# A change to a kernel

A Trainium2 kernel in raw Bass. Each change is traced through the code before it is run; then its result is given, and at the end why.

## The inputs

From the reference program:

~~~python
D_MODEL = 1024
BATCH = 1
SEQ = 512
DEPTH = 2
GRID_W = 64
CTX_LEN = 256
N_MIXERS = 4
MIX_CONV = 0
MIX_POOL = 1
MIX_MLA = 2
MIX_CHUNK = 3
BRANCH = D_MODEL
EPS = 1e-6
CONV_WIDTH = 31
POOL_WINDOWS = (2, 4, 8, 16)
POOL_GROUP = BRANCH // len(POOL_WINDOWS)
MLA_HEADS = D_MODEL // 128
MLA_NOPE = 128
MLA_ROPE = 64
MLA_V = 128
MLA_Q_RANK = 3 * D_MODEL // 8
MLA_KV_RANK = D_MODEL // 4
MLA_KVC = MLA_KV_RANK + MLA_ROPE
MLA_SCALE = (MLA_NOPE + MLA_ROPE) ** -0.5
ROPE_THETA = 10000.0
Q_BLOCK = 128
CHUNK = 128
CHUNK_GROUPS = 8
CHUNK_GC = BRANCH // CHUNK_GROUPS
N_MIXERS_2 = 2
FOURIER_GROUPS = 4
FOURIER_GROUP_DIM = D_MODEL // FOURIER_GROUPS
RET_HEADS = 4
RET_QK_DIM = D_MODEL // RET_HEADS
RET_V_DIM = 2 * RET_QK_DIM
RET_CHUNK = 128
ROPE_BASE = 10000.0
D_FF = -(-8 * D_MODEL // (3 * 256)) * 256
_drawn_inputs = setup_inputs
def setup_inputs(seed=0):
    out = dict(first_inputs(seed))
    for name, value in second_inputs(seed + 1).items():
        if name != "x":
            out[name + "_2"] = value
    return out
def setup_inputs(seed=0):
    import zlib
    import numpy as np
    out = dict(_drawn_inputs(seed))
    spreads = {}
    factors = {'norm_g': 3.66,
     'b_mod': 6.531,
     'cv_db': 8.0,
     'cv_ln_g': 8.0,
     'cv_ln_b': 24.666,
     'pl_scale': 6.11,
     'b_ada_2': 3.622,
     'norm_mix_g_2': 56.96,
     'norm_ffn_g_2': 7.585,
     'final_norm_g_2': 7.746,
     'b_ada_final_2': 4.284}
    for name, (base, spread) in spreads.items():
        noise = np.random.default_rng([zlib.crc32(name.encode()), seed]).standard_normal(out[name].shape)
        drawn = base * np.exp(spread * noise) if base else spread * noise
        out[name] = jnp.asarray(drawn.astype(out[name].dtype))
    for name, factor in factors.items():
        out[name] = (out[name] * factor).astype(out[name].dtype)
    return out
~~~

## The kernel

This version passes the check below. Parts that the changes do not touch are left out, as marked.

~~~python
from contextlib import ExitStack
import numpy as np
import concourse.bass as bass
from concourse import mybir
F32 = mybir.dt.float32
F32R = mybir.dt.float32r
ALU = mybir.AluOpType
ACT = mybir.ActivationFunctionType
P = 128
T = 512
D = 1024
DC = D // P
EPS = 1e-6
TAPS = 31
HALO = TAPS // 2
ROW = T + 2 * HALO
WINDOWS = (2, 4, 8, 16)
PAD = WINDOWS[-1] // 2
GROUPS = 4
GD = D // GROUPS
HEADS = 4
DK = D // HEADS
DV = 2 * DK
FF = -(-8 * D // (3 * 256)) * 256
FC = FF // P
PARTS = (8, 8, FC - 16)
SLOTS = 4
UNIT = 1024
MOD_COLS = 20 * DC
MOD_GROUPS = MOD_COLS // 4
MOD_1 = 12
V_C = 0
V_BIAS = V_C + 2 * DC
V_GAIN = V_BIAS + MOD_COLS
V_DW = V_GAIN + 7 * DC
V_DB = V_DW + TAPS * DC
V_LNG = V_DB + DC
V_LNB = V_LNG + DC
V_POOL = V_LNB + DC
V_COLS = V_POOL + DC
DVE_CHUNKS = ((0,), (2, 3), (4, 5), (6, 7))
PE_TAPS = 16
ACT_TAPS = 13
BUSY = {"std": 1, "norm": 2, "conv": 6, "squares": 3, "layer norm": 4, "first norm": 4}
SHIFT = [3 * DC * n for n in range(7)]
G_START = 4
FIRST_PLACES = 10
BY_VECTOR = 2
def due(j, first):
    upto = lambda j: 0 if j < first else min(j + 1, 2 * (j - first + 1))
    return range(upto(j - 1), upto(j))
def sums_before(m):
    return max(m - 1, 1)
def starts(parts):
    at, found = 0, {}
    for name, n in parts:
        found[name] = at
        at += n
    return found, at
def head_order(of):
    out = []
    for h in range(HEADS):
        out += [of("qk", h), of("v", h), of("sc", h)]
        if 0 < h < HEADS - 1:
            out.append(of("ro", h - 1))
        out += [of("g", h), of("av", h)]
    return out + [of("ro", HEADS - 2), of("ro", HEADS - 1)]
def both_ffn(layer, n_in, n_out):
    return [x for p, n in enumerate(PARTS)
            for x in ((f"in{layer}{p}", n_in(n)), (f"out{layer}{p}", n_out))]
# ... lines 71 to 81 left out
UH, RH = U0["qk2"] - U0["qk1"], R0["qk2"] - R0["qk1"]
# ... lines 83 to 87 left out
ZH = Z0["q2"] - Z0["q1"]
SH = {n: i + 1 for i, n in enumerate((2,))}
RB = {n: i + 2 for i, n in enumerate(n for n in SH if n != 2)}
# ... lines 91 to 94 left out
ZRH = ZR0["q2"] - ZR0["q1"]
STATS = ["n0", "cv", "n1", "n2", "n3", "n4"] + [f"h{h}" for h in range(HEADS)] + ["n5", "n6"]
ST = {name: i for i, name in enumerate(STATS)}
AHEAD = ('n2',)
# ... lines 99 to 102 left out
SPREAD = {s: i for i, s in enumerate(s for s in STATS if s != "n2")}
H0 = {n: DC * i for i, n in enumerate((0, 1, 3, 4, 5, 6))}
TW = T // 2 + 2
TAPS_FIRST = TAPS + 1 + 4 * TAPS
TAPS_LEFT = TAPS_FIRST + 2 * (TAPS - PE_TAPS)
def build_program(nc, t):
    with ExitStack() as ctx:
        sem = lambda name: ctx.enter_context(nc.semaphore(name))
        sb = lambda name, shape, dt=F32: ctx.enter_context(nc.sbuf_tensor(name, shape, dt))
# ... lines 112 to 118 left out
        sq = sb("sq", [P, T])
        ssum = sb("ssum", [P, T])
        diag = sb("diag", [P, T])
        rb = sb("rb", [P, T])
        ident = sb("ident", [P, P])
        ones = sb("ones", [P, P])
        vec = sb("vec", [P, V_COLS])
        c_1 = sb("c_1", [P, DC])
        c_2 = sb("c_2", [P, DC])
        mraw = sb("mraw", [P, MOD_COLS])
        mtmp = sb("mtmp", [P, SLOTS])
        mod = sb("mod", [P, MOD_COLS])
        aff = sb("aff", [P, DC])
# ... lines 132 to 139 left out
        def phase(*parts, above=8 * T):
            with ExitStack() as s:
                if above:
                    s.enter_context(nc.sbuf_tensor(f"above_{parts[0][0]}", [P, above], F32))
                return [s.enter_context(nc.sbuf_tensor(n, shape, dt)) for n, shape, dt in parts]
# ... lines 145 to 173 left out
        ps = lambda name: ctx.enter_context(nc.psum_tensor(name, [P, T], F32))
# ... lines 175 to 177 left out
        c_all = ctx.enter_context(nc.psum_tensor("c_all", [P, 2 * T], F32))
# ... lines 179 to 181 left out
        x_in = [sem(f"x_in{b}") for b in range(4)]
        vec_in, cnt_in, fr_in, rot_in, mask_in, y_out = (
            sem(n) for n in ("vec_in", "cnt_in", "fr_in", "rot_in", "mask_in", "y_out"))
        hi_done = sem("hi_done")
        lo_done = sem("lo_done")
        unit_used = sem("unit_used")
        tile_done = sem("tile_done")
        left = [sem(f"left_bank{b}") for b in range(SLOTS)]
        zeroed, const_ready, c_ready = sem("zeroed"), sem("const_ready"), sem("c_ready")
        msum_step, msum_copied = sem("msum_step"), sem("msum_copied")
        c_diag_ready, c_all_done = sem("c_diag_ready"), sem("c_all_done")
        first_sum, first_mod, x_sum = sem("first_sum"), sem("first_mod"), sem("x_sum")
        rb_ready, xr_ready = sem("rb_ready"), sem("xr_ready")
        mod_step = sem("mod_step")
        sq_ready, sum_step, sq_used = sem("sq_ready"), sem("sum_step"), sem("sq_used")
        pair_sum = sem("pair_sum")
        pool_tap = sem("pool_tap")
        dg_in, pe_taps = sem("dg_in"), sem("pe_taps")
        product_ready = sem("product_ready")
        v_done = sem("v_done")
        stat_done, std_ready, rstd_ready, bc_done, mean_done, centered, scaled = (
            sem(n) for n in ("stat_done", "std_ready", "rstd_ready", "bc_done", "mean_done", "centered", "scaled"))
        m_ready, hh_ready, hl_ready = sem("m_ready"), sem("hh_ready"), sem("hl_ready")
        z_ready, zh_ready, zl_ready = sem("z_ready"), sem("zh_ready"), sem("zl_ready")
        halo_ready, y_ready, tap_done, ln_silu = sem("halo_ready"), sem("y_ready"), sem("tap_done"), sem("ln_silu")
# ... lines 207 to 212 left out
        def wait_unit(eng, name, n, i=0, per=SLOTS):
            eng.wait_ge(unit_used, per * i + (U0[name] + n + 1))
        def wait_left(eng, name, n, i=0, per=SLOTS):
            eng.wait_ge(left[n % SLOTS], (per // SLOTS) * i + ((R0[name] + n) // SLOTS + 1))
        def at(buf, i):
            return buf[:, i, :] if isinstance(i, int) else buf[:, bass.ds(i, 1), :].rearrange("p a n -> p (a n)")
        block = ctx.enter_context(nc.Block())
        @block.sync
        def _(sp):
            def four(name, a, first, width=UNIT, i=0, per_u=SLOTS, per_a=SLOTS, fresh=False):
                for s in range(SLOTS):
                    if not fresh:
                        sp.wait_ge(lo_done, per_u * i + (U0[name] + s + 1 - SLOTS))
                    src = a[bass.ds(per_a * i + (first + s), 1)].rearrange("a p n -> p (a n)")
                    sp.dma_start(w_raw[:, s, 0:width], src).then_inc(raw_in[s], 16)
            def later(name, n):
                U0[f"{name}+{n}"] = U0[name] + SLOTS * n
                return f"{name}+{n}"
            def mods(g, i=0, per=1):
                for s in range(SLOTS):
                    if isinstance(g, int) and g == G_START:
                        sp.wait_ge(first_sum, FIRST_PLACES + s + 1)
                    else:
                        sp.wait_ge(msum_step, SLOTS * per * i + (SLOTS * (g - 1 - G_START) + s + 1))
                    src = t["w_mods"][bass.ds(SLOTS * per * i + (SLOTS * g + s), 1)].rearrange("a p n -> p (a n)")
                    sp.dma_start(mods_ring[:, s, :], src).then_inc(mods_in[s], 16)
            def first_blocks(a, b):
                for n in range(a, b):
                    if n >= FIRST_PLACES:
                        sp.wait_ge(first_sum, n - FIRST_PLACES + 1)
                    sp.dma_start(first_place(n), t["w_mods"][n]).then_inc(first_in[n % FIRST_PLACES], 16)
            sp.dma_start(vec[:], t["vectors"]).then_inc(vec_in, 16)
            for b in range(4):
                sp.dma_start(x[:, 2 * b:2 * b + 2, :], t["x_t"][:, 2 * b:2 * b + 2, :]).then_inc(x_in[b], 16)
            first_blocks(0, 2 * BY_VECTOR)
            four("cv_ab", t["cv_ab"], 0, fresh=True)
            first_blocks(2 * BY_VECTOR, 2 * DC)
            mods(4)
            with sp.Fori(1, 4) as i:
                four("cv_ab", t["cv_ab"], 0, i=i)
            sp.dma_start(cv_dg[:], t["cv_dg"]).then_inc(dg_in, 16)
            mods(5)
            for b in range(2):
                four(later("cv_g", b), t["cv_g"], SLOTS * b)
            four(later("cv_out", 0), t["cv_out"], 0)
            mods(6)
            four(later("cv_out", 1), t["cv_out"], SLOTS)
            mods(7)
            mods(8)
            mods(9)
            four(later("pl_v", 0), t["pl_v"], 0)
            sp.wait_ge(zl_ready, Z0["cv"] + DC)
            sp.dma_start(pl_cnt[:], t["pl_cnt"]).then_inc(cnt_in, 16)
            sp.dma_start(fr_raw, t["dft_feature"]).then_inc(fr_in, 16)
            four(later("pl_v", 1), t["pl_v"], SLOTS)
            mods(10)
# ... lines 269 to 309 left out
            def mask_load(h):
                sp.dma_start(mask[:], t["decay"][bass.ds(h, 1)].rearrange("a p n -> p (a n)")).then_inc(mask_in, 16)
            sp.wait_ge(zl_ready, Z0["f02"] + PARTS[2])
            sp.dma_start(rot[:], t["rotary"]).then_inc(rot_in, 16)
            mask_load(0)
            four("qk0", t["ret"], 0)
            four("v0", t["ret"], 4)
            four("g0", t["ret"], 8)
            four("qk1", t["ret"], 16)
            sp.wait_ge(zl_ready, Z0["p0"] + 4)
            mask_load(1)
            four("v1", t["ret"], 20)
            with sp.Fori(0, HEADS - 2) as h:
                four("ro0", t["ret"], 12, i=h, per_u=UH, per_a=16)
                four("g1", t["ret"], 24, i=h, per_u=UH, per_a=16)
                four("qk2", t["ret"], 32, i=h, per_u=UH, per_a=16)
                sp.wait_ge(zl_ready, ZH * h + (Z0["p1"] + 4))
                mask_load(h + 2)
                four("v2", t["ret"], 36, i=h, per_u=UH, per_a=16)
# ... lines 329 to 332 left out
            for c in range(DC):
                sp.wait_ge(out_ready, c + 1)
                sp.dma_start(t["y_t"][:, c, :], x[:, c, :]).then_inc(y_out, 16)
            sp.wait_ge(y_out, 16 * DC)
        @block.gpsimd
        def _(pool):
# ... lines 339 to 347 left out
            def lo_part(u, s):
                pool.wait_ge(hi_done, u + 1)
                pool.tensor_tensor(w_lo[:, s, :], w_raw[:, s, :], w_hi[:, s, :].bitcast(F32),
                                   ALU.subtract).then_inc(lo_done, 1)
# ... lines 352 to 374 left out
            def tap(k):
                product = (sq, diag)[(k - 1) % 2]
                if k < ACT_TAPS:
                    pool.wait_ge(pool_tap, k)
                    pool.tensor_scalar(product[:], cv_y[:, ROW + k:ROW + k + T],
                                       vec[:, V_DW + DC * k + 1:V_DW + DC * k + 2], None,
                                       ALU.mult).then_inc(product_ready, 1)
                pool.wait_ge(product_ready, k)
                if k >= ACT_TAPS:
                    pool.wait_ge(pool_tap, k)
                pool.tensor_tensor(cv_acc[:, 1, :], cv_acc[:, 1, :], product[:], ALU.add).then_inc(pool_tap, 1)
            y_and_lo_parts(0, 0)
            pool.wait_ge(y_ready, 2)
            pool.tensor_scalar(cv_acc[:, 1, :], cv_y[:, ROW:ROW + T], vec[:, V_DW + 1:V_DW + 2],
                               vec[:, V_DB + 1:V_DB + 2], ALU.mult, ALU.add).then_inc(pool_tap, 1)
            for i in range(1, 4):
                y_and_lo_parts(i, 4 * i - 3)
# ... lines 392 to 412 left out
        def _(act):
            def refill(name, s, i=0, per=SLOTS):
                u = U0[name] + s + SLOTS
                if u >= N_UNITS:
                    return
                act.wait_ge(raw_in[u % SLOTS], 16 * (per // SLOTS) * i + 16 * (u // SLOTS + 1))
                act.wait_ge(unit_used, per * i + (u + 1 - SLOTS))
                act.activation(w_hi[:, u % SLOTS, :], w_raw[:, u % SLOTS, :], ACT.Copy).then_inc(hi_done, 1)
            def square(stat, c, src, i=0, per=0):
                if SS0[stat] + c:
                    act.wait_ge(sum_step, per * i + (SS0[stat] + c))
                if c == 0 and ST[stat]:
                    act.wait_ge(stat_done, i + ST[stat])
                act.activation(sq[:], src, ACT.Square).then_inc(sq_ready, 1)
            def load_table(function):
                act.activation(spare[:], eps[:], function)
            def std(stat, n):
                act.wait_ge(stat_done, stat + 1)
                act.wait_ge(const_ready, 1)
                act.activation(stdev[:], ps_stat[:, 0:4], ACT.Sqrt, bias=eps[:], scale=1.0 / n).then_inc(std_ready, 1)
            def norm(n):
                for c in range(DC):
                    act.wait_ge(m_ready, H0[n] + c + 1)
                    act.activation(h_hi[:, c, :], m_buf[:, c % 2, :], ACT.Identity,
                                   bias=mod[:, SHIFT[n] + c:SHIFT[n] + c + 1]).then_inc(hh_ready, 1)
            def hi(dst, q):
                act.activation(dst, z_buf[:, q, :], ACT.Copy).then_inc(zh_ready, 1)
            def shift_hi(n, scale):
                act.activation(sh[:, :, 0], mod[:, SHIFT[n]:SHIFT[n] + DC], ACT.Copy, scale=scale).then_inc(sh_hi, 1)
            def scaled_hi(dst, n, chunks):
                for c in chunks:
                    act.wait_ge(aff_ready, n)
                    act.activation(dst[:, c, :], x[:, c, :], ACT.Copy, scale=aff[:, c:c + 1]).then_inc(xa_hi, 1)
            def out(name, stat, ahead=None, first=0, shift=None):
                for j in range(DC):
# ... lines 448 to 456 left out
                        scaled_hi(ahead, int(stat[1]), due(j, first))
                    if name != "pl_out" or j < SLOTS:
                        refill(name, j)
            act.wait_ge(const_ready, 1)
            act.wait_ge(vec_in, 16)
            act.activation(c_2[:], vec[:, V_C + DC:V_C + 2 * DC], ACT.Silu)
            act.activation(c_1[:], vec[:, V_C:V_C + DC], ACT.Silu).then_inc(c_ready, 1)
            load_table(ACT.Sqrt)
            for c in range(DC):
                if c % 2 == 0:
                    act.wait_ge(x_in[c // 2], 16)
                if c >= 2:
                    act.wait_ge(x_sum, max(c - 2, 1))
                act.activation((sq, rb)[c % 2][:], x[:, c, :], ACT.Square).then_inc(sq_ready, 1)
            std(ST["n0"], D)
            def first_hi(u):
                act.wait_ge(raw_in[u], 16)
                act.activation(w_hi[:, u, :], w_raw[:, u, :], ACT.Copy).then_inc(hi_done, 1)
            def first_h(c):
                bias = mod[:, c:c + 1]
                if c < BY_VECTOR:
                    act.wait_ge(m_ready, c + 1)
                    act.activation(h_hi[:, c, :], m_buf[:, c % 2, :], ACT.Identity, bias=bias).then_inc(hh_ready, 1)
                    return
                m = (ps_stat, ps_bc)[c % 2]
                act.wait_ge(xr_ready, c - BY_VECTOR + 1)
                act.wait_ge(first_mod, 2 * c + 2)
                act.wait_ge(hl_ready, max(c - 1, 1))
                act.activation(m[:], cv_g[:, c, :], ACT.Identity, bias=bias, scale=aff[:, c:c + 1]).then_inc(m_ready, 1)
                act.wait_ge(m_ready, c + 1)
                act.activation(h_hi[:, c, :], m[:], ACT.Copy).then_inc(hh_ready, 1)
            first_hi(0)
            first_hi(1)
            act.wait_ge(bc_done, 1)
            act.wait_ge(x_sum, DC - 1)
            act.activation(rb[:], ps_bc[:], ACT.Copy).then_inc(rb_ready, 1)
            first_h(0)
            first_hi(2)
            first_h(1)
            first_hi(3)
            for c in range(BY_VECTOR, DC):
                first_h(c)
            def ab(i):
                for q in range(2):
                    wait_unit(act, "cv_ab", 2 * q, i)
                    if not isinstance(i, int):
                        act.wait_ge(y_ready, 2 * i + (q - 1))
                    act.activation(cv_g[:, 2 * q, :], bank[2 * q][:], ACT.Copy).then_inc(left[2 * q], 1)
                    refill("cv_ab", 2 * q, i)
                    wait_unit(act, "cv_ab", 2 * q + 1, i)
                    act.activation(cv_g[:, 2 * q + 1, :], bank[2 * q + 1][:], ACT.Sigmoid).then_inc(left[2 * q + 1], 1)
                    refill("cv_ab", 2 * q + 1, i)
            ab(0)
# ... lines 510 to 512 left out
            def products(k, n):
                for m in range(k, k + n):
                    act.wait_ge(pool_tap, sums_before(m))
                    if m == ACT_TAPS:
                        act.wait_ge(product_ready, ACT_TAPS - 1)
                    act.activation((sq, diag)[(m - 1) % 2][:], cv_y[:, ROW + m:ROW + m + T], ACT.Copy,
                                   scale=vec[:, V_DW + DC * m + 1:V_DW + DC * m + 2]).then_inc(product_ready, 1)
            def gate_tile(j):
                wait_unit(act, "cv_g", j)
                act.activation(cv_g[:, j, :], bank[j % SLOTS][:], ACT.Silu).then_inc(left[j % SLOTS], 1)
                refill("cv_g", j)
# ... lines 524 to 531 left out
            for c in range(DC):
                act.wait_ge(centered, c + 1)
                if c >= 2:
                    act.wait_ge(pair_sum, c // 2)
                act.activation((sq, ssum)[c % 2][:], cv_acc[:, c, :], ACT.Square).then_inc(sq_ready, 1)
            std(ST["cv"], D)
            load_table(ACT.Silu)
            gate_tile(SLOTS)
            gate_tile(SLOTS + 1)
            for c in range(DC + 1):
                if c in (2, 5):
                    gate_tile(SLOTS + 2 + c // 3)
                if c < DC:
                    act.wait_ge(scaled, c + 1)
                    act.activation(cv_acc[:, c, :], cv_acc[:, c, :], ACT.Silu, bias=vec[:, V_LNB + c:V_LNB + c + 1],
                                   scale=vec[:, V_LNG + c:V_LNG + c + 1]).then_inc(ln_silu, 1)
                if c:
                    act.wait_ge(z_ready, ZR0["cv"] + c)
# ... lines 550 to 582 left out
            for n in range(8):
                act.wait_ge(tile_done, n + 1)
                act.activation(ab_hi[:, n % 4, (n // 4) * T:(n // 4 + 1) * T], fr_bank[n][:], ACT.Copy,
                               scale=rstd[:, n % 4:n % 4 + 1]).then_inc(ab_ready, 1)
            for k in range(GROUPS):
                act.wait_ge(tile_done, 8 + 3 * k + 1)
# ... lines 589 to 646 left out
            def gate_silu(name, s, h=0):
                wait_unit(act, name, s, h, UH)
                act.activation(sg[:, s, :], bank[s][:], ACT.Silu).then_inc(left[s], 1)
                refill(name, s, h, UH)
            def copy_result(h, n):
                for j in range(4):
                    act.wait_ge(tile_done, 8 * h + (TD_HEAD + 8 * n + 4 + j + 1))
                    act.activation(yh[:, j, :], bank[j][:], ACT.Copy).then_inc(left[j], 1)
            def head_squares(h, n):
                for j in range(4):
                    act.wait_ge(centered, 4 * h + (DC + 4 * n + j + 1))
                    square(f"h{n}", j, yh[:, j, :], h, SS0["h1"] - SS0["h0"])
# ... lines 659 to 719 left out
        def _(v):
            steps = {"mod": 0}
            def add_bias(a, n):
                v.wait_ge(msum_copied, -(-(a + n) // 4) - G_START)
                v.tensor_tensor(mod[:, a:a + n], mraw[:, a:a + n], vec[:, V_BIAS + a:V_BIAS + a + n],
                                ALU.add).then_inc(mod_step, 1)
                steps["mod"] += 1
            def prepare(n):
                add_bias(SHIFT[n], 2 * DC)
                v.wait_ge(mod_step, steps["mod"])
                v.scalar_tensor_tensor(aff[:], mod[:, SHIFT[n] + DC:SHIFT[n] + 2 * DC], 1.0,
                                       vec[:, V_GAIN + n * DC:V_GAIN + (n + 1) * DC], ALU.add,
                                       ALU.mult).then_inc(aff_ready, 1)
            def gate(n, j):
                c = SHIFT[n] + 2 * DC + j
                return mod[:, c:c + 1]
            def add_square(stat, c, i=0, per=0, per_sq=0):
                v.wait_ge(sq_ready, per_sq * i + (SQ0[stat] + c + 1))
                if SS0[stat] + c:
                    v.wait_ge(sum_step, per * i + (SS0[stat] + c))
                so_far = ps_stat if stat in AHEAD else ssum
                if c == 0:
                    v.tensor_copy(so_far[:], sq[:]).then_inc(sum_step, 1)
                else:
                    v.tensor_tensor((so_far if c < DC - 1 else ssum)[:], so_far[:], sq[:],
                                    ALU.add).then_inc(sum_step, 1)
            def shift_lo(n, scale):
                v.wait_ge(aff_ready, n)
                v.wait_ge(sh_hi, SH[n])
                v.scalar_tensor_tensor(sh[:, :, 1], mod[:, SHIFT[n]:SHIFT[n] + DC], scale, sh[:, :, 0].bitcast(F32),
                                       ALU.mult, ALU.subtract).then_inc(sh_lo, 1)
            def scaled_lo(dst_hi, dst_lo, stat, chunks):
                for c in chunks:
                    v.wait_ge(xa_hi, XA0[stat] + c + 1)
                    v.scalar_tensor_tensor(dst_lo[:, c, :], x[:, c, :], aff[:, c:c + 1], dst_hi[:, c, :].bitcast(F32),
                                           ALU.mult, ALU.subtract).then_inc(xa_lo, 1)
            def inverse(stat):
                v.wait_ge(std_ready, stat + 1)
                v.reciprocal(rstd[:], stdev[:]).then_inc(rstd_ready, 1)
            def norm(n, stat, lo=True):
                if STATS[stat] not in AHEAD:
                    prepare(n)
# ... lines 762 to 776 left out
            def sum_mods(g, i=0):
                sum_blocks(g, range(SLOTS), i)
                end_mods(g, i)
            def sum_blocks(g, blocks, i=0):
                if g > G_START:
                    v.wait_ge(msum_copied, i + (g - G_START))
                for s in blocks:
                    v.wait_ge(mods_in[s], 16 * i + 16 * (g - G_START + 1))
                    v.tensor_tensor_reduce(out=mods_ring[:, s, :], in0=mods_ring[:, s, :], in1=c_all[:], scale=1.0,
                                           scalar=0.0, op0=ALU.mult, op1=ALU.add,
                                           accum_out=mtmp[:, s:s + 1]).then_inc(msum_step, 1)
            def end_mods(g, i=0):
                v.wait_ge(msum_step, SLOTS * i + SLOTS * (g - G_START + 1))
                dst = mraw[:, 4 * g:4 * g + 4] if isinstance(i, int) else mraw[:, bass.ds(4 * i + 4 * g, 4)]
                v.tensor_copy(dst, mtmp[:]).then_inc(msum_copied, 1)
            def c_diagonal(column):
                for k in range(DC):
                    v.tensor_scalar(c_diag[:, k * P:(k + 1) * P], ident[:], column(k), None,
                                    ALU.mult).then_inc(c_diag_ready, 1)
            def z_free(z, i=0, per=0):
                if not isinstance(i, int) or per * i + z >= 2:
                    v.wait_ge(zl_ready, per * i + (z - 1))
            def lo(dst, hi, z, q, i=0, per=0):
                v.wait_ge(zh_ready, per * i + (z + 1))
                v.tensor_tensor(dst, z_buf[:, q, :], hi, ALU.subtract).then_inc(zl_ready, 1)
            def out(name, n, stat, per_unit=1, g=None, upto=2, ahead=None, first=0, shift=None):
                for j in range(DC):
# ... lines 804 to 808 left out
                    v.scalar_tensor_tensor(x[:, j, :], bank[j % SLOTS][:], gate(n, j), x[:, j, :],
                                           ALU.mult, ALU.add).then_inc(left[j % SLOTS], 1)
                    if stat is not None and j < (DC if ahead else DC - 1):
                        add_square(stat, j)
                    if ahead is not None:
                        if j == first and shift:
                            shift_lo(int(stat[1]), shift)
                        scaled_lo(*ahead, stat, due(j, first))
            def first_sums(c):
                for n in (2 * c, 2 * c + 1):
                    col = DC * (n % 2) + n // 2
                    v.wait_ge(first_in[n % FIRST_PLACES], 16 * (n // FIRST_PLACES + 1))
                    v.tensor_tensor_reduce(out=first_place(n), in0=first_place(n), in1=c_all[:], scale=1.0, scalar=0.0,
                                           op0=ALU.mult, op1=ALU.add,
                                           accum_out=mraw[:, col:col + 1]).then_inc(first_sum, 1)
            def first_mods(c):
                two = lambda b, a: b[:, a + c:a + c + DC + 1:DC]
                v.wait_ge(first_sum, 2 * c + 2)
                v.tensor_tensor(two(mod, 0), two(mraw, 0), two(vec, V_BIAS), ALU.add).then_inc(first_mod, 1)
                v.wait_ge(first_mod, 2 * c + 1)
                v.scalar_tensor_tensor(aff[:, c:c + 1], mod[:, DC + c:DC + c + 1], 1.0,
                                       vec[:, V_GAIN + c:V_GAIN + c + 1], ALU.add, ALU.mult).then_inc(first_mod, 1)
            def first_m(c):
                v.wait_ge(first_mod, 2 * c + 2)
                v.scalar_tensor_tensor(m_buf[:, c % 2, :], x[:, c, :], aff[:, c:c + 1], ps_bc[:],
                                       ALU.mult, ALU.mult).then_inc(m_ready, 1)
            def first_lo(c):
                v.wait_ge(hh_ready, c + 1)
                h = h_hi[:, c, :].bitcast(F32)
                if c < BY_VECTOR:
                    v.scalar_tensor_tensor(h_lo[:, c, :], m_buf[:, c % 2, :], mod[:, c:c + 1], h, ALU.add,
                                           ALU.subtract).then_inc(hl_ready, 1)
                else:
                    v.tensor_tensor(h_lo[:, c, :], (ps_stat, ps_bc)[c % 2][:], h, ALU.subtract).then_inc(hl_ready, 1)
            v.wait_ge(const_ready, 1)
            v.wait_ge(c_ready, 1)
            c_diagonal(lambda k: c_1[:, k:k + 1])
            for c in range(1, DC):
                v.wait_ge(sq_ready, c + 1)
                if c == 1:
                    v.tensor_tensor(ssum[:], sq[:], rb[:], ALU.add).then_inc(x_sum, 1)
                else:
                    v.wait_ge(x_sum, c - 1)
                    v.tensor_tensor(ssum[:], ssum[:], (sq, rb)[c % 2][:], ALU.add).then_inc(x_sum, 1)
            v.wait_ge(vec_in, 16)
            v.wait_ge(c_all_done, 1)
            first_sums(0)
            first_mods(0)
            inverse(ST["n0"])
            v.wait_ge(rb_ready, 1)
            first_m(0)
            first_sums(1)
            first_mods(1)
            first_lo(0)
            first_m(1)
            for c in range(BY_VECTOR, DC):
                first_sums(c)
                first_mods(c)
                first_lo(c - 1)
            first_lo(DC - 1)
            sum_mods(G_START)
            acc = (ps_bc, ps_stat)
            def first_tap(q, c, k, bias=True):
                y, weight = cv_y[:, c * ROW + k:c * ROW + k + T], vec[:, V_DW + DC * k + c:V_DW + DC * k + c + 1]
                if bias:
                    v.tensor_scalar(acc[q][:], y, weight, vec[:, V_DB + c:V_DB + c + 1], ALU.mult,
                                    ALU.add).then_inc(tap_done, 1)
                else:
                    v.tensor_scalar(acc[q][:], y, weight, None, ALU.mult).then_inc(tap_done, 1)
            def later_tap(q, c, k, out=None):
                if isinstance(k, int):
                    y, weight = cv_y[:, c * ROW + k:c * ROW + k + T], vec[:, V_DW + DC * k + c:V_DW + DC * k + c + 1]
                else:
                    y, weight = cv_y[:, bass.ds(k + c * ROW, T)], vec[:, bass.ds(DC * k + (V_DW + c), 1)]
                v.scalar_tensor_tensor(acc[q][:] if out is None else out, y, weight, acc[q][:], ALU.mult,
                                       ALU.add).then_inc(tap_done, 1)
            v.wait_ge(y_ready, 1)
            first_tap(0, 0, 0)
# ... lines 887 to 894 left out
            v.wait_ge(tap_done, TAPS)
            v.tensor_tensor(cv_acc[:, 0, :], acc[0][:], cv_acc[:, 0, :], ALU.add).then_inc(tap_done, 1)
            done = TAPS + 1
            for chunks in DVE_CHUNKS[1:]:
# ... lines 899 to 914 left out
            for q, c in enumerate(DVE_CHUNKS[-1]):
                v.wait_ge(tap_done, done + q - 1)
                v.tensor_tensor(cv_acc[:, c, :], bank[q][:], cv_acc[:, c, :], ALU.add).then_inc(tap_done, 1)
            sum_mods(5)
            add_bias(SHIFT[0] + 2 * DC, DC)
            v.wait_ge(mean_done, 1)
            for c in range(DC + 1):
                if c < DC:
                    v.scalar_tensor_tensor(cv_acc[:, c, :], bank[2][:], -1.0 / D, cv_acc[:, c, :],
                                           ALU.mult, ALU.add).then_inc(centered, 1)
                if c >= 2 and c % 2 == 0:
                    v.wait_ge(sq_ready, SQ0["cv"] + c)
                    if c > 2:
                        v.wait_ge(sq_used, c // 2 - 1)
                    v.tensor_tensor(diag[:], sq[:], ssum[:], ALU.add).then_inc(pair_sum, 1)
            sum_blocks(6, (0, 1))
            inverse(ST["cv"])
            sum_blocks(6, (2,))
            v.wait_ge(bc_done, SPREAD["cv"] + 1)
            for c in range(DC + 2):
# ... lines 935 to 941 left out
                if c >= 2:
                    n = c - 2
                    lo(f_lo[:, n, :], f_hi[:, n, :].bitcast(F32), Z0["cv"] + n, n % 2)
            v.wait_ge(mod_step, steps["mod"])
            sum_blocks(6, (3,))
            end_mods(6)
# ... lines 948 to 958 left out
            for j in range(DC):
# ... lines 960 to 962 left out
                while span < w:
                    length -= span
                    dst = pl_s[:, span.bit_length() % 2, :]
                    v.tensor_tensor(dst[:, 0:length], src[:, 0:length], src[:, span:span + length],
                                    ALU.add).then_inc(win_step, 1)
                    ws += 1
                    v.wait_ge(win_step, ws)
# ... lines 970 to 1008 left out
            def both_halves(q, sine):
                half, back = slice(0, T // 2 + 1), slice(1, T // 2)
                v.scalar_tensor_tensor(z_buf[:, q, half], sine[:, half], sign[:, q:q + 1], s_buf[:, 0, half],
                                       ALU.mult, ALU.add)
                return v.scalar_tensor_tensor(z_buf[:, q, T - 1:T // 2:-1], sine[:, back], sign[:, 1 - q:2 - q],
                                              s_buf[:, 0, back], ALU.mult, ALU.add)
# ... lines 1015 to 1058 left out
            SSH = SS0["h1"] - SS0["h0"]
# ... lines 1060 to 1082 left out
            def zr_before(n, half):
                if n == 0:
                    return ZR0["qk0"] + 2
                return ZR0[f"q{n}"] if half == 0 else ZR0[f"k{n}"]
# ... lines 1087 to 1101 left out
            def head_add(h, n, tiles=range(DC)):
                for j in tiles:
                    wait_unit(v, f"ro{n}", j // 2, h, UH)
                    v.scalar_tensor_tensor(x[:, j, :], bank[j % SLOTS][:], gate(4, j), x[:, j, :],
                                           ALU.mult, ALU.add).then_inc(left[j % SLOTS], 1)
            def head_sum(h, n):
                ss = SS0[f"h{n}m"]
                for j in range(4):
                    wait_left(v, f"av{n}", j, h, RH)
                v.wait_ge(sum_step, SSH * h + ss)
                v.tensor_tensor(ssum[:], yh[:, 0, :], yh[:, 1, :], ALU.add).then_inc(sum_step, 1)
                for j in (2, 3):
                    v.wait_ge(sum_step, SSH * h + (ss + j - 1))
                    v.tensor_tensor(ssum[:], ssum[:], yh[:, j, :], ALU.add).then_inc(sum_step, 1)
            def head_center(h, n):
                v.wait_ge(mean_done, h + (n + 2))
                for j in range(4):
                    v.scalar_tensor_tensor(yh[:, j, :], ps_bc[:], -1.0 / DV, yh[:, j, :],
                                           ALU.mult, ALU.add).then_inc(centered, 1)
            def head_sum_squares(h, n):
                for j in range(4):
                    add_square(f"h{n}", j, h, SSH, 4)
            def head_gate(h, n):
                for j in range(4):
                    wait_left(v, f"g{n}", j, h, RH)
                    v.tensor_tensor(yh[:, j, :], yh[:, j, :], sg[:, j, :], ALU.mult).then_inc(scaled, 1)
            def head_result(h, n, y_hi, y_lo):
                z0 = Z0[f"y{n}"]
                v.wait_ge(bc_done, h + (SPREAD[f"h{n}"] + 1))
                for j in range(5):
                    if j < 4:
                        v.wait_ge(scaled, 4 * h + (DC + 4 * n + j + 1))
                        z_free(z0 + j, h, ZH)
                        v.tensor_tensor(z_buf[:, j % 2, :], yh[:, j, :], ps_bc[:], ALU.mult).then_inc(z_ready, 1)
                    if j:
                        m = j - 1
                        lo(y_lo[:, m, :], y_hi[:, m, :].bitcast(F32), z0 + m, m % 2, h, ZH)
# ... lines 1139 to 1143 left out
            def middle(h, n):
                head_sum(h, n)
                head_center(h, n)
                head_sum_squares(h, n)
                rotary(0, h, n + 1)
                inverse(h + ST[f"h{n}"])
                rotary(1, h, n + 1)
                head_gate(h, n)
                head_result(h, n, f_hi, f_lo)
                head_rest(h, n + 1)
# ... lines 1154 to 1173 left out
        def _(pe):
            def three(out, w_h, w_l, m_h, m_l, start, stop):
                pe.matmul(out, w_h, m_h, start=start, stop=False)
                pe.matmul(out, w_h, m_l, start=False, stop=False)
                return pe.matmul(out, w_l, m_h, start=False, stop=stop)
            def bank_ready(name, n, i=0, per=SLOTS):
                before = (R0[name] + n) // SLOTS
                if not isinstance(i, int) or before:
                    pe.wait_ge(left[n % SLOTS], (per // SLOTS) * i + before)
            def unit_ready(name, n, i=0, per=SLOTS):
                pe.wait_ge(lo_done, per * i + (U0[name] + n + 1))
            def tile(s, k, a_hi, a_lo, chunks, offset=0):
                w = slice((offset + k) * P, (offset + k + 1) * P)
                return three(bank[s][:], w_hi[:, s, w], w_lo[:, s, w], a_hi[:, k, :], a_lo[:, k, :],
                             k == 0, k == chunks - 1)
# ... lines 1189 to 1207 left out
            def h_part(n):
                return lambda k: pe.wait_ge(hl_ready, H0[n] + k + 1)
            def z_part(name):
                return lambda k: pe.wait_ge(zl_ready, Z0[name] + k + 1)
            def keep_busy(n, out):
                for _ in range(n):
                    pe.matmul(out[:], ones[:], vec[:, 0:T], start=True, stop=True)
            def columns(src, start, stop):
                for j in range(4):
                    last = pe.matmul(ps_stat[:, j:j + 1], src[:, j * P:(j + 1) * P], ones[:, 0:1],
                                     start=start and j == 0, stop=stop and j == 3)
                return last
            def stat(name, i=0, per=0):
                if name in AHEAD or name[0] == "h":
                    pe.wait_ge(sum_step, per * i + (SS0[name] + (4 if name[0] == "h" else DC)))
                    columns(ssum, True, True).then_inc(stat_done, 1)
                    return
                pe.wait_ge(sum_step, SS0[name] + DC - 1)
                columns(ssum, True, False)
                pe.wait_ge(sq_ready, SQ0[name] + DC)
                columns(sq, False, True).then_inc(stat_done, 1)
                keep_busy(BUSY["std"], ps_bc)
            def spread(s):
                pe.wait_ge(rstd_ready, s + 1)
                for j in range(4):
                    last = pe.matmul(ps_bc[:, j * P:(j + 1) * P], rstd[:, j:j + 1].to_broadcast([P, P]), ident[:],
                                     start=True, stop=True)
                last.then_inc(bc_done, 1)
            def mean(n):
                pe.wait_ge(sum_step, n)
                pe.matmul(ps_bc[:], ones[:], ssum[:], start=True, stop=True).then_inc(mean_done, 1)
            def out(name, a_hi, a_lo, ready, together=SLOTS):
                four_tiles(name, 0, a_hi, a_lo, ready=ready, together=together)
                four_tiles(name, SLOTS, a_hi, a_lo)
            def spread_c(n):
                for k in range(DC):
                    pe.wait_ge(c_diag_ready, DC * n + k + 1)
                    last = pe.matmul(c_all[:, k * P:(k + 1) * P], ones[:], c_diag[:, k * P:(k + 1) * P],
                                     start=True, stop=True)
                last.then_inc(c_all_done, 1)
            pe.wait_ge(const_ready, 1)
            spread_c(0)
            pe.wait_ge(x_sum, DC - 1)
            columns(ssum, True, True).then_inc(stat_done, 1)
            pe.wait_ge(vec_in, 16)
            keep_busy(BUSY["std"], bank[0])
            spread(ST["n0"])
            keep_busy(BUSY["first norm"], bank[0])
            four_tiles("cv_ab", 0, h_hi, h_lo, ready=h_part(0), upto=DC - 2)
            with pe.Fori(1, 4) as i:
                four_tiles("cv_ab", 0, h_hi, h_lo, i=i)
            four_tiles("cv_g", 0, h_hi, h_lo)
            pe.wait_ge(dg_in, 16)
            for q, c in enumerate(DVE_CHUNKS[-1]):
                pe.wait_ge(y_ready, c + 1)
                bank_ready("cv_g", SLOTS + q)
# ... lines 1264 to 1276 left out
            def pair_columns(c):
                pe.wait_ge(pair_sum, c + 1)
                columns(diag, c == 0, c == DC // 2 - 1).then_inc(stat_done if c == DC // 2 - 1 else sq_used, 1)
            between = {5: lambda: pair_columns(0), 8: lambda: pair_columns(1), 11: lambda: pair_columns(2),
                       14: lambda: pair_columns(3), 19: lambda: spread(ST["cv"])}
# ... lines 1282 to 1361 left out
            def ffn(layer, n):
                for p, chunks in enumerate(PARTS):
                    name = f"in{layer}{p}"
                    if p == 0:
                        four_tiles(name, 0, h_hi, h_lo, ready=h_part(n))
                    with pe.Fori(1 if p == 0 else 0, chunks // 2) as i:
                        four_tiles(name, 0, h_hi, h_lo, i=i)
                    four_tiles(f"out{layer}{p}", 0, f_hi, f_lo, chunks, ready=z_part(f"f{layer}{p}"),
                               together=2)
                    four_tiles(f"out{layer}{p}", SLOTS, f_hi, f_lo, chunks)
# ... lines 1372 to 1375 left out
            SSH = SS0["h1"] - SS0["h0"]
            def qk_units(h, n, units):
                for s in units:
                    unit_ready(f"qk{n}", s, h, UH)
                    bank_ready(f"qk{n}", s, h, RH)
                    for k in range(DC):
                        last = tile(s, k, h_hi, h_lo, DC)
                    last.then_inc(unit_used, 1)
# ... lines 1384 to 1413 left out
            def scores(h, n):
                z = Z0["qk0"] + 4 if n == 0 else Z0[f"k{n}"] + 2
                pe.wait_ge(zl_ready, ZH * h + z)
                for j in range(4):
                    bank_ready(f"sc{n}", j, h, RH)
                    cols = slice(j * P, (j + 1) * P)
                    for c in range(2):
                        last = three(bank[j][:], qk_hi[:, 2 + c, cols], qk_lo[:, 2 + c, cols],
                                     qk_hi[:, c, :], qk_lo[:, c, :], c == 0, c == 1)
                    last.then_inc(tile_done, 1)
            def project_unit(h, n, u, y_hi, y_lo, tiles=(0, 1)):
                unit_ready(f"ro{n}", u, h, UH)
                for d in tiles:
                    bank_ready(f"ro{n}", 2 * u + d, h, RH)
                    for k in range(4):
                        w = slice((4 * d + k) * P, (4 * d + k + 1) * P)
                        last = three(bank[(2 * u + d) % SLOTS][:], w_hi[:, u, w], w_lo[:, u, w], y_hi[:, k, :],
                                     y_lo[:, k, :], k == 0, k == 3)
                if tiles[-1] == 1:
                    last.then_inc(unit_used, 1)
            def project(h, n, y_hi, y_lo):
                def share(u, d, k):
                    w = slice((4 * d + k) * P, (4 * d + k + 1) * P)
                    return three(bank[(2 * u + d) % SLOTS][:], w_hi[:, u, w], w_lo[:, u, w], y_hi[:, k, :],
                                 y_lo[:, k, :], k == 0, k == 3)
# ... lines 1439 to 1451 left out
            def gate(h, n, units=range(SLOTS)):
                for s in units:
                    unit_ready(f"g{n}", s, h, UH)
                    bank_ready(f"g{n}", s, h, RH)
                    for k in range(DC):
                        last = tile(s, k, h_hi, h_lo, DC)
                    last.then_inc(unit_used, 1)
            def result(h, n):
                pe.wait_ge(zl_ready, ZH * h + (Z0[f"p{n}"] + 4))
                for j in range(4):
                    bank_ready(f"av{n}", j, h, RH)
                    cols = slice(j * P, (j + 1) * P)
                    for s in range(4):
                        last = three(bank[j][:], v_hi[:, s, cols], v_lo[:, s, cols], f_hi[:, 4 + s, :],
                                     f_lo[:, 4 + s, :], s == 0, s == 3)
                    last.then_inc(tile_done, 1)
# ... lines 1468 to 1470 left out
            def middle(h, n):
                gate(h, n)
                result(h, n)
                qk_units(h, n + 1, (0,))
                mean(SSH * h + (SS0[f"h{n}m"] + 3))
                qk_units(h, n + 1, (1, 2))
                stat(f"h{n}", h, SSH)
                qk_units(h, n + 1, (3,))
                spread(h + ST[f"h{n}"])
                v_units(h, n + 1, range(SLOTS))
                scores(h, n + 1)
# ... lines 1482 to 1517 left out
TD_HEAD = 8 + 3 * GROUPS
def tiles_of(w):
    k, n = w.shape
    return w.reshape(k // P, P, n // P, P).transpose(2, 1, 0, 3).reshape(n // P, P, k)
def columns(v):
    return v.reshape(-1, P).T
# ... lines 1524 to 1593 left out
def kernel(**inputs):
    import concourse.bacc as bacc
    from concourse.bass_utils import run_bass_kernel_spmd
    arrays = {n: np.ascontiguousarray(v) for n, v in layout({k: np.asarray(v) for k, v in inputs.items()}).items()}
    arrays.update(tables())
    nc = bacc.Bacc("TRN2", target_bir_lowering=False, num_devices=1)
    t = {n: nc.dram_tensor(n + "_in", v.shape, F32, kind="ExternalInput").ap() for n, v in arrays.items()}
    t["y_t"] = nc.dram_tensor("y_t", (P, DC, T), F32, kind="ExternalOutput").ap()
    build_program(nc, t)
    y = run_bass_kernel_spmd(nc, [{n + "_in": v for n, v in arrays.items()}], core_ids=[0]).results[0]["y_t"]
    return np.ascontiguousarray(y.transpose(1, 0, 2).reshape(D, T).T[None])
~~~

## The check

Each version is built for the chip and then run in the instruction-level simulator with its race detector on. The run must end, and the outputs must be finite and agree with the reference within bounds. A version can fail by a data race, a semaphore race, a deadlock, NaN or inf, wrong values, a read of memory that it has not written, or a refusal by the build. The simulator fills memory that was never written with NaN and refuses most reads of bytes that still belong to an earlier tile. The race detector takes semaphore waits and drains, with what follows from them, as order. Queue order serves between TensorE's matmuls and transposes, except in the row-tile case below; on another engine it does not order a compute instruction's write after an earlier compute instruction's read, whatever the distance. It also counts as data races, when nothing orders them, two engines on one PSUM bank and 32-partition quadrant, reads included; two matmuls from different row tiles of one tiling mode into one bank and quadrant; and two Pool instructions in which different Q7 cores both read or both write the same 16 partitions, the cores being counted from each operand's start partition. A wait on an engine's compute instruction covers its earlier compute instructions. Most reads of SBUF or PSUM bytes last written under another tensor's name are refused, padding included.

## Change 1, to the kernel above

~~~diff
--- before.py
+++ after.py
@@ -191,6 +191,7 @@
         msum_step, msum_copied = sem("msum_step"), sem("msum_copied")
         c_diag_ready, c_all_done = sem("c_diag_ready"), sem("c_all_done")
         first_sum, first_mod, x_sum = sem("first_sum"), sem("first_mod"), sem("x_sum")
+        x_used, gain_ready = sem("x_used"), sem("gain_ready")
         rb_ready, xr_ready = sem("rb_ready"), sem("xr_ready")
         mod_step = sem("mod_step")
         sq_ready, sum_step, sq_used = sem("sq_ready"), sem("sum_step"), sem("sq_used")
@@ -244,11 +245,11 @@
             sp.dma_start(vec[:], t["vectors"]).then_inc(vec_in, 16)
             for b in range(4):
                 sp.dma_start(x[:, 2 * b:2 * b + 2, :], t["x_t"][:, 2 * b:2 * b + 2, :]).then_inc(x_in[b], 16)
-            first_blocks(0, 2 * BY_VECTOR)
             four("cv_ab", t["cv_ab"], 0, fresh=True)
-            first_blocks(2 * BY_VECTOR, 2 * DC)
+            first_blocks(0, 2 * DC)
+            four("cv_ab", t["cv_ab"], 0, i=1)
             mods(4)
-            with sp.Fori(1, 4) as i:
+            with sp.Fori(2, 4) as i:
                 four("cv_ab", t["cv_ab"], 0, i=i)
             sp.dma_start(cv_dg[:], t["cv_dg"]).then_inc(dg_in, 16)
             mods(5)
@@ -466,9 +467,16 @@
                 if c % 2 == 0:
                     act.wait_ge(x_in[c // 2], 16)
                 if c >= 2:
-                    act.wait_ge(x_sum, max(c - 2, 1))
+                    act.wait_ge(x_sum, c // 2)
                 act.activation((sq, rb)[c % 2][:], x[:, c, :], ACT.Square).then_inc(sq_ready, 1)
-            std(ST["n0"], D)
+            def first_mods(c):
+                act.wait_ge(first_sum, 2 * c + 2)
+                act.wait_ge(gain_ready, 1)
+                act.activation(aff[:, c:c + 1], mraw[:, DC + c:DC + c + 1], ACT.Identity,
+                               bias=mod[:, DC + c:DC + c + 1],
+                               scale=vec[:, V_GAIN + c:V_GAIN + c + 1]).then_inc(first_mod, 1)
+                act.activation(mod[:, c:c + 1], mraw[:, c:c + 1], ACT.Identity,
+                               bias=vec[:, V_BIAS + c:V_BIAS + c + 1]).then_inc(first_mod, 1)
             def first_hi(u):
                 act.wait_ge(raw_in[u], 16)
                 act.activation(w_hi[:, u, :], w_raw[:, u, :], ACT.Copy).then_inc(hi_done, 1)
@@ -486,15 +494,15 @@
                 act.wait_ge(m_ready, c + 1)
                 act.activation(h_hi[:, c, :], m[:], ACT.Copy).then_inc(hh_ready, 1)
             first_hi(0)
+            std(ST["n0"], D)
             first_hi(1)
             act.wait_ge(bc_done, 1)
-            act.wait_ge(x_sum, DC - 1)
+            act.wait_ge(x_sum, DC // 2)
             act.activation(rb[:], ps_bc[:], ACT.Copy).then_inc(rb_ready, 1)
-            first_h(0)
             first_hi(2)
-            first_h(1)
             first_hi(3)
-            for c in range(BY_VECTOR, DC):
+            for c in range(DC):
+                first_mods(c)
                 first_h(c)
             def ab(i):
                 for q in range(2):
@@ -821,15 +829,8 @@
                     v.tensor_tensor_reduce(out=first_place(n), in0=first_place(n), in1=c_all[:], scale=1.0, scalar=0.0,
                                            op0=ALU.mult, op1=ALU.add,
                                            accum_out=mraw[:, col:col + 1]).then_inc(first_sum, 1)
-            def first_mods(c):
-                two = lambda b, a: b[:, a + c:a + c + DC + 1:DC]
-                v.wait_ge(first_sum, 2 * c + 2)
-                v.tensor_tensor(two(mod, 0), two(mraw, 0), two(vec, V_BIAS), ALU.add).then_inc(first_mod, 1)
+            def first_m(c):
                 v.wait_ge(first_mod, 2 * c + 1)
-                v.scalar_tensor_tensor(aff[:, c:c + 1], mod[:, DC + c:DC + c + 1], 1.0,
-                                       vec[:, V_GAIN + c:V_GAIN + c + 1], ALU.add, ALU.mult).then_inc(first_mod, 1)
-            def first_m(c):
-                v.wait_ge(first_mod, 2 * c + 2)
                 v.scalar_tensor_tensor(m_buf[:, c % 2, :], x[:, c, :], aff[:, c:c + 1], ps_bc[:],
                                        ALU.mult, ALU.mult).then_inc(m_ready, 1)
             def first_lo(c):
@@ -843,27 +844,24 @@
             v.wait_ge(const_ready, 1)
             v.wait_ge(c_ready, 1)
             c_diagonal(lambda k: c_1[:, k:k + 1])
-            for c in range(1, DC):
-                v.wait_ge(sq_ready, c + 1)
-                if c == 1:
-                    v.tensor_tensor(ssum[:], sq[:], rb[:], ALU.add).then_inc(x_sum, 1)
-                else:
-                    v.wait_ge(x_sum, c - 1)
-                    v.tensor_tensor(ssum[:], ssum[:], (sq, rb)[c % 2][:], ALU.add).then_inc(x_sum, 1)
             v.wait_ge(vec_in, 16)
+            v.scalar_tensor_tensor(mod[:, DC:2 * DC], vec[:, V_BIAS + DC:V_BIAS + 2 * DC], 1.0,
+                                   vec[:, V_GAIN:V_GAIN + DC], ALU.add, ALU.mult).then_inc(gain_ready, 1)
+            for p in range(DC // 2):
+                v.wait_ge(sq_ready, 2 * p + 2)
+                if p >= 2:
+                    v.wait_ge(x_used, p - 1)
+                v.tensor_tensor((ssum, diag)[p % 2][:], sq[:], rb[:], ALU.add).then_inc(x_sum, 1)
+            inverse(ST["n0"])
             v.wait_ge(c_all_done, 1)
             first_sums(0)
-            first_mods(0)
-            inverse(ST["n0"])
             v.wait_ge(rb_ready, 1)
             first_m(0)
             first_sums(1)
-            first_mods(1)
             first_lo(0)
             first_m(1)
             for c in range(BY_VECTOR, DC):
                 first_sums(c)
-                first_mods(c)
                 first_lo(c - 1)
             first_lo(DC - 1)
             sum_mods(G_START)
@@ -1247,8 +1245,10 @@
                 last.then_inc(c_all_done, 1)
             pe.wait_ge(const_ready, 1)
             spread_c(0)
-            pe.wait_ge(x_sum, DC - 1)
-            columns(ssum, True, True).then_inc(stat_done, 1)
+            for p in range(DC // 2):
+                pe.wait_ge(x_sum, p + 1)
+                last = p == DC // 2 - 1
+                columns((ssum, diag)[p % 2], p == 0, last).then_inc(stat_done if last else x_used, 1)
             pe.wait_ge(vec_in, 16)
             keep_busy(BUSY["std"], bank[0])
             spread(ST["n0"])
~~~

### Trace

1. The diff, in its order:
- Semaphores `x_used` and `gain_ready` are added.
- SP: the first `cv_ab` load goes ahead of all 16 first blocks. The `i=1` load goes before `mods(4)`, and the `Fori` starts at 2. This touches `w_raw`, `raw_in`, `first_in` and `mods_in`.
- ScalarE: the square loop waits on `c // 2`. A new `first_mods` writes `aff` and `mod`. `std` moves after `first_hi(0)`, and the order of `first_h` and `first_hi` changes.
- VectorE: its `first_mods` is removed, and `first_m` waits for `2 * c + 1`. A gain operation writes `mod[:, DC:2*DC]`. Pair sums go to `ssum` and `diag`, and `inverse` moves earlier.
- TensorE: four `columns` groups accumulate in `ps_stat`, incrementing `x_used` and then `stat_done`.

2. Can SP stall on the early `i=1` load? Its waits are `lo_done >= 4*1 + (U0["cv_ab"]+s+1-4)`. With U0 = 0 for the first unit these are 1 to 4. `lo_done` comes from `lo_part`, after `hi_done`, after `first_hi(0..3)`, which needs `raw_in[u] >= 16` from the first load. That load is already issued. The body of `y_and_lo_parts` is left out. The printed chain uses nothing from `mods(4)`, because VectorE reaches `sum_mods(G_START)` only after all first sums. `first_blocks` waits for at most `first_sum >= 6`, which the first three `first_sums` calls give. `raw_in[s]` reaches 32 only after slot s has been consumed, so `first_hi` cannot meet a mixed count. No cycle appears in the printed lines.

3. Square buffers. ScalarE writes sq at c=0 and rb at c=1 without a wait. At c=2 and c=3 it waits for `x_sum >= 1`, at c=4 and c=5 for 2, and at c=6 and c=7 for 3. VectorE at p waits for `sq_ready >= 2p+2`, reads both and increments `x_sum`. Every overwrite follows its read. The later `rb` copy waits for `x_sum >= 4`, which also covers the last square.

4. Are `ssum` and `diag` reused safely? p=0 writes ssum and p=1 writes diag. p=2 waits for `x_used >= 1` and p=3 for `x_used >= 2`. TensorE increments `x_used` after its first and second groups, then once more after its third. The reuse of each buffer follows its matmul reads.

5. PSUM accumulation over four pairs. `columns` starts only at p=0, j=0 and stops at p=3, j=3. As the Trainium skill's PSUM page has it, a first-marked matmul clears the bits of the whole bank on the written quadrants. Columns 1 to 3 therefore overwrite at p=0, and every later pair adds. No other matmul enters `ps_stat` between. `std` waits for `stat_done >= 1`, given by the last group. The sum contains all eight squares.

6. Is the scale algebra right? VectorE writes `(b + 1) * gain` into `mod[:, DC:2*DC]`. ScalarE then computes `mraw * gain + (b+1)*gain`, which equals `(mraw + b + 1)*gain`. `gain_ready` and `first_sum >= 2c+2` order the two VectorE results before the reads, and `vec_in` was awaited by both engines. `[P,1]` scale and bias operands in SBUF are legal for an ACTIVATE. The numbers are right.

7. Progress of the first norm. ScalarE's `first_mods(0)` needs `first_sum >= 2`, given by `first_sums(0)` before `first_m(0)`. `first_m(0)` then raises `m_ready`. `first_mods(1)` needs 4, given by `first_sums(1)`, which stands before `first_lo(0)`. At c=2, `first_sums(2)` precedes `first_lo(1)`. At c=7, `first_sums(7)` precedes `first_lo(6)`. `inverse` needs `std`, which needs TensorE's four groups, and those need pair sums issued earlier. There is no circular wait.

8. Which edge orders the shift column before its use as bias? ScalarE at c=0 issues the `aff` write, which takes `first_mod` to 1, then the write of `mod[:, c:c + 1]`, which takes it to 2. The next engine instruction is in `first_h(0)`: `act.wait_ge(m_ready, c + 1)`, then an Identity activation with `bias=bias`, where `bias = mod[:, c:c+1]`. So the read directly follows the write of the same column on the same engine.

9. Does `m_ready >= 1` imply that the `mod` write is complete? `first_m(0)` increments it after `v.wait_ge(first_mod, 2 * c + 1)`, which is 1, and after `rb_ready >= 1`. The value 1 is reached by the `aff` activation alone. A wait covers the instruction and its earlier ones, but the `mod` activation is later. `rb_ready` is earlier still. The chain through VectorE stops one instruction short of the write.

10. Could another wait supply the edge? Between the write and the read at c=0 only the `m_ready` wait stands. The branch `if c < BY_VECTOR` returns before `act.wait_ge(first_mod, 2 * c + 2)`, so the self-wait that c=2 to c=7 receive is not executed. At c=1 the same pattern appears: `first_m(1)` waits for 3, while the column's write gives 4. The removed version had VectorE wait for `2 * c + 2` before `first_m`, so `m_ready` carried completion of both columns.

11. Is ScalarE queue order enough? Strict FIFO on that engine is start order. The Trainium skill's VectorE page, on the DRAIN, reports that a ScalarE accumulator output used as the next operation's `scale` is read stale without a semaphore. The access here is the same kind: a one-column result taken as a pointer operand by the very next activation. The elapsed time of `first_m` is likely to hide it in values, but elapsed time is not an ordering edge.

12. The remaining columns. `first_lo(0)` and `first_lo(1)` read `mod[:, c]` after `hh_ready >= c+1`, a later ScalarE instruction than the write, so they are covered. For c=2 on, `first_mod >= 2c+2` orders both `aff` and `mod` before the activation. `first_m` reads `aff[:, c]` after `2c+1`, which is exactly that write. At c=2, overwriting `ps_stat` follows `hl_ready >= 1`. At c=3, overwriting `ps_bc` follows `hl_ready >= 2`, after both `first_m` reads.

13. Weighing: deadlock, accumulation and algebra close. What remains is an unordered write and read of `mod[:, 0:1]`, and likewise `mod[:, 1:2]`, on ScalarE. It holds on every schedule as a missing edge and is met first at c=0. The values would probably be right, so the race detector is the expected point of failure. The only doubt is whether it counts this adjacent same-engine read after write. The forecast is a data race.

Verdict before the run: it fails with a data race (chance of passing: 8 in 100).

### Result

The version failed with a data race.

~~~text
RaceCondition: Single-core race (core 0)
READ(mod) without proper synchronization with prior op WRITE(mod) which is Activation instruction #19, but this READ is only synchronized with Activation instructions through #18.
Prior Instruction I-1785 : ACT Activation out=[dt.float32@mod_set:[[160, 128], [1, 1]]] in=[dt.float32@mraw_set:[[160, 128], [1, 1]], dt.float32@vec_set+16:[[512, 128], [1, 1]], 1, 0] func=ActivationFunctionType.Identity  update:S[first_mod]++1
Current Instruction I-1787 : ACT Activation wait:S[m_ready]>=1 out=[dt.float32r@h_hi_set:[[4096, 128], [1, 512]]] in=[dt.float32@m_buf_set:[[1024, 128], [1, 512]], dt.float32@mod_set:[[160, 128], [1, 1]], 1, 0] func=ActivationFunctionType.Identity  update:S[hh_ready]++1
~~~

## Trying a fix

Steps 8 to 10 found this: I-1785, Activation #19, is the `mod[:, 0:1]` write, and I-1787 reads it behind `m_ready` >= 1, which covers only #18, the `aff` write. A self-wait in the `BY_VECTOR` branch mends columns 0 and 1, leaving `first_m` its early start.

~~~diff
--- before.py
+++ after.py
@@ -484,4 +484,5 @@
                 bias = mod[:, c:c + 1]
                 if c < BY_VECTOR:
+                    act.wait_ge(first_mod, 2 * c + 2)
                     act.wait_ge(m_ready, c + 1)
                     act.activation(h_hi[:, c, :], m_buf[:, c % 2, :], ACT.Identity, bias=bias).then_inc(hh_ready, 1)
~~~

`first_mod` reaches `2 * c + 2` exactly with the write of `mod[:, c:c + 1]`, so the bias read in both early columns now has its edge, as columns 2 to 7 already had. Both increments stand earlier in ScalarE's own queue, so the wait cannot deadlock, and no count changes. The remaining risk is a second fault hidden behind the first, perhaps at a left-out use of `x_sum` or `diag`; the printed orderings make that unlikely. Chance of passing: 88 in 100.

The patched version passed the check.

The pass confirms that the edge was missing and that no second fault was hidden behind it in the simulator; the patched version was not run on a chip. The patch cures the fault for columns 0 and 1 and gives up no part of the change. Waiting for `2 * c + 2` in VectorE's `first_m` would also mend it, but would hold `first_m` until the `mod` write.

## Why change 1 failed

The rule comes from the message: a same-engine read of `mod` needs a completion edge from its write. In the passing kernel VectorE's `first_m` waited for `2 * c + 2`, so `m_ready` carried both columns.

The stale one-column reads that the Trainium skill's VectorE page measures are of back-to-back operations. Here the 512-column `first_m` would likely outlast the small activation, so harm on a chip is unclear.

The trace in hindsight. The forecast was right. Steps 8 to 10 decided it, and their counts hold: 1 against the needed 2 at c=0, and 3 against 4 at c=1. Step 2 rested on `U0` being 0 and on left-out lines. The result settles the doubt in step 13: the detector does count this adjacent same-engine read after write. The pass of the patched version also bears out, for the simulator only, the load order, pair sums and scale algebra.

To carry over. When operations move to the engine that later reads their results, check every branch for a wait that covers each write it reads. A round trip through another engine orders only what that engine's own wait covered, here `2 * c + 1` where `2 * c + 2` was needed.
